# A change to a kernel

A Trainium2 kernel in raw Bass. Each change is traced through the code before it is run; then its result is given, and at the end why.

## The inputs

From the reference program:

~~~python
D_MODEL = 1024
BATCH = 1
SEQ = 512
DEPTH = 2
DEC_BATCH = 8
DEC_SEQ = 16
PAST_LEN = 512
CHUNK = 64
D_FF = 2816
N_HEADS = 8
N_KV_HEADS = 2
HEAD_DIM = 64
GROUP = N_HEADS // N_KV_HEADS
WINDOW = 128
WIN_CHUNKS = WINDOW // CHUNK
ATT_SCALE = HEAD_DIM ** -0.5
ATT_WIDTH = N_HEADS * HEAD_DIM
KV_WIDTH = N_KV_HEADS * HEAD_DIM
POOL_WIDTH = 256
POOL_WINDOWS = (2, 4, 8, 16)
N_POOL_GROUPS = 4
POOL_GROUP = POOL_WIDTH // N_POOL_GROUPS
POOL_HIST = 15
CONV_WIDTH = 256
CONV_K = 3
CONV_HIST = CONV_K - 1
N_BRANCH = 3
MIX_WIDTH = POOL_WIDTH + ATT_WIDTH + CONV_WIDTH
IN_WIDTH = POOL_WIDTH + ATT_WIDTH + 2 * KV_WIDTH + 3 * CONV_WIDTH + N_BRANCH * D_MODEL
N_NORMS = 6
RMS_EPS = 1e-6
kernel_name = "hybrid_streaming_pool_swa_conv_step"
_drawn_inputs = setup_inputs
def setup_inputs(seed: int = 0) -> dict:
    key = jax.random.key(seed)
    ks = jax.random.split(key, 24)
    f32 = jnp.float32
    def nrm(k, shape, scale):
        return jax.random.normal(k, shape, f32) * scale
    kv_rows = min(WINDOW, PAST_LEN)
    return {
        "x_prompt": nrm(ks[0], (BATCH, SEQ, D_MODEL), 1.0),
        "x_sample": nrm(ks[1], (DEC_BATCH, DEC_SEQ, D_MODEL), 1.0),
        "state_pool": nrm(ks[2], (DEPTH, DEC_BATCH, POOL_HIST, POOL_WIDTH), 1.0),
        "state_conv": nrm(ks[3], (DEPTH, DEC_BATCH, CONV_HIST, CONV_WIDTH), 1.0),
        "cache_k": nrm(ks[4], (DEPTH, DEC_BATCH, kv_rows, N_KV_HEADS, HEAD_DIM), 1.0),
        "cache_v": nrm(ks[5], (DEPTH, DEC_BATCH, kv_rows, N_KV_HEADS, HEAD_DIM), 1.0),
        "norm_g": 1.0 + nrm(ks[6], (DEPTH, N_NORMS, D_MODEL), 0.02),
        "ffn1_w_gate": nrm(ks[7], (DEPTH, D_MODEL, D_FF), D_MODEL ** -0.5),
        "ffn1_w_up": nrm(ks[8], (DEPTH, D_MODEL, D_FF), D_MODEL ** -0.5),
        "ffn1_w_down": nrm(ks[9], (DEPTH, D_FF, D_MODEL), D_FF ** -0.5),
        "w_in": nrm(ks[10], (DEPTH, D_MODEL, IN_WIDTH), D_MODEL ** -0.5),
        "b_gate": nrm(ks[11], (DEPTH, N_BRANCH * D_MODEL), 0.02),
        "w_pool": nrm(ks[12], (DEPTH, N_POOL_GROUPS, POOL_GROUP, POOL_GROUP), POOL_GROUP ** -0.5),
        "pool_scale": 1.0 + nrm(ks[13], (DEPTH, POOL_WIDTH), 0.02),
        "sinks": nrm(ks[14], (DEPTH, N_HEADS), 0.5),
        "w_conv": nrm(ks[15], (DEPTH, CONV_K, CONV_WIDTH), CONV_K ** -0.5),
        "w_branch": nrm(ks[16], (DEPTH, MIX_WIDTH, D_MODEL), POOL_WIDTH ** -0.5),
        "w_out": nrm(ks[17], (DEPTH, D_MODEL, D_MODEL), D_MODEL ** -0.5),
        "ffn2_w_gate": nrm(ks[18], (DEPTH, D_MODEL, D_FF), D_MODEL ** -0.5),
        "ffn2_w_up": nrm(ks[19], (DEPTH, D_MODEL, D_FF), D_MODEL ** -0.5),
        "ffn2_w_down": nrm(ks[20], (DEPTH, D_FF, D_MODEL), D_FF ** -0.5),
    }
def setup_inputs(seed=0):
    import zlib
    import numpy as np
    out = dict(_drawn_inputs(seed))
    spreads = {}
    factors = {'b_gate': 6.921, 'pool_scale': 4.25, 'sinks': 8.0}
    for name, (base, spread) in spreads.items():
        noise = np.random.default_rng([zlib.crc32(name.encode()), seed]).standard_normal(out[name].shape)
        drawn = base * np.exp(spread * noise) if base else spread * noise
        out[name] = __import__('jax').numpy.asarray(drawn.astype(out[name].dtype))
    for name, factor in factors.items():
        out[name] = (out[name] * factor).astype(out[name].dtype)
    return out
~~~

## The kernel

This version passes the check below. Parts that the changes do not touch are left out, as marked.

~~~python
from contextlib import ExitStack
import numpy as np
import concourse.bass as bass
import concourse.mybir as mybir
F32 = mybir.dt.float32
F32R = mybir.dt.float32r
ALU = mybir.AluOpType
ACT = mybir.ActivationFunctionType
AX = mybir.AxisListType.X
ds = bass.ds
P = 128
D = 1024
SEQ, DEC_B, DEC_T = 512, 8, 16
DEPTH = 2
NT = SEQ + DEC_B * DEC_T
HT = NT // 2
HP = SEQ - HT
KD = D // P
FF = 2816
NF = FF // P
FG = NF // 2
CHUNK, HD, NH, NKV = 64, 64, 8, 2
NG = NH // NKV
WIN = 128
# ... lines 25 to 31 left out
FFN_PAIRS = 2 * (FG + KD // 2)
# ... lines 33 to 35 left out
MIX_GROUPS = 4 * MIX_PROJ + 12 * KD + 2 * KD
GROUPS = 8 * FFN_PAIRS + MIX_GROUPS
FFN_PAIR0 = (0, FFN_PAIRS + MIX_PAIRS)
FFN_GROUP0 = (0, 4 * FFN_PAIRS + MIX_GROUPS)
MIX_PAIR0, MIX_GROUP0 = FFN_PAIRS, 4 * FFN_PAIRS
LOADS = 4
PC_G, PC_BG, PC_PS, PC_WC = 0, 48, 72, 74
# ... lines 43 to 53 stand in the diff
def trunk_kernel(nc, x_prompt, x_sample, state_pool, state_conv, cache_k, cache_v, norm_g, ffn1_w_gate,
                 ffn1_w_up, ffn1_w_down, w_in, b_gate, w_pool, pool_scale, sinks, w_conv, w_branch, w_out,
                 ffn2_w_gate, ffn2_w_up, ffn2_w_down, c_ident, c_ones, c_count,
# ... lines 57 to 59 left out
    with ctx:
# ... lines 61 to 68 left out
        def own(name, cols, dt=F32):
            return view(name, cols, take(4 * cols), dt)
        TB = 4 * NT
        at_h, at_x, at_mid, at_y = take(KD * TB), take(2 * KD * TB), take(24 * TB), take(KD * TB)
        h = view("h", KD * NT, at_h)
        x_hi = view("x_hi", KD * NT, at_x, F32R)
        x_lo = view("x_lo", KD * NT, at_x + KD * TB, F32R)
# ... lines 76 to 81 left out
        rows = view("rows", 5 * D, at_mid)
# ... lines 83 to 98 left out
        w_hi = [own(f"w_hi{s}", FG * P, F32R) for s in range(2)]
        w_lo = [own(f"w_lo{s}", FG * P, F32R) for s in range(2)]
# ... lines 101 to 103 left out
        up = [view(f"up{s}", HT, at_tmp + 4 * HT * (4 + s)) for s in range(2)]
        mid = [view(f"mid{s}", HT, at_tmp + 4 * HT * (6 + s)) for s in range(2)]
        sig = [view(f"sig{s}", HT, at_tmp + 4 * HT * (2 + s)) for s in range(6)]
        PB = 4 * (WIN + 1) + 4
        prob = [view(f"prob{s}", PB, at_tmp + 4 * PB * s) for s in range(3)]
# ... lines 109 to 117 stand in the diff
        assert 32 * P + 4 * PE_W <= 6 * 4 * HT
        inv_x = [own(f"inv_x{s}", HT) for s in range(2)]
        xv = [own(f"xv{s}", HT) for s in range(2)]
        k_s = own("k_s", DEC_B * KEYS_S)
        at_vs = take(4 * DEC_B * P)
# ... lines 123 to 126 left out
        prm_rows = view("prm_rows", DEPTH * P, at_kr)
# ... lines 128 to 132 left out
        wp_now = own("wp_now", 2 * P)
        ident, ones = own("ident", P), own("ones", P)
        count = own("count", 2 * 17)
        prm = own("prm", DEPTH * NPC)
        sink_p, sink_s = own("sink_p", DEPTH * 4), own("sink_s", DEPTH)
# ... lines 138 to 143 stand in the diff
        ps = ctx.enter_context(nc.psum_tensor("ps", [P, 8, 512], F32))
        BY, BX = (4, 5), (6, 7)
        def sem(name):
            return ctx.enter_context(nc.semaphore(name))
        raw_loaded = [sem("raw_loaded0"), sem("raw_loaded1")]
        w_hi_made = sem("w_hi_made")
        w_split = sem("w_split")
        group_done = sem("group_done")
        evac = sem("evac")
        silu_done = sem("silu_done")
        mid_made = sem("mid_made")
        mid_hi_made = sem("mid_hi_made")
# ... lines 156 to 164 stand in the diff
        sig_done = sem("sig_done")
        merged = sem("merged")
# ... lines 167 to 176 left out
        new_rows_made = sem("new_rows_made")
        d_made = sem("d_made")
# ... lines 179 to 189 stand in the diff
        class Own:
            def __init__(self, eng, sem_):
                self.eng, self.sem, self.base, self.n, self.outer = eng, sem_, 0, 0, []
            def inc(self, ins):
                ins.then_inc(self.sem, 1)
                self.n += 1
            def wait(self, back=0):
                self.eng.wait_ge(self.sem, self.base + self.n - back)
# ... lines 198 to 200 left out
            def end(self, times):
# ... lines 202 to 204 left out
        def tile(t, k, hf=None):
            return t[:, k * NT:(k + 1) * NT] if hf is None else t[:, k * NT + hf * HT:k * NT + hf * HT + HT]
        def at_tile(t, k, hf):
            return t[:, ds(k * NT + hf * HT, HT)]
        def bank(b, n=HT):
            return ps[:, b, 0:n]
# ... lines 211 to 222 left out
        def q_parts(j, hf):
            pr = q_t[:, 0:NG * SEQ].rearrange("p (c j t) -> p c j t", j=NG, t=CHUNK)[:, :, j]
            if hf == 0:
                return [(pr[:, 0:HT // CHUNK], slice(0, HT), HT // CHUNK)]
            sm = q_t[:, NG * SEQ:].rearrange("p (b j t) -> p b j t", j=NG, t=DEC_T)[:, :, j]
            return [(pr[:, HT // CHUNK:], slice(0, HP), HP // CHUNK), (sm, slice(HP, HT), DEC_B)]
        def cut(ap, sl, b):
            ap = ap[:, sl]
# ... lines 231 to 244 stand in the diff
            for hd in range(NH):
                out.append((sink_s[DEC_T * hd:DEC_T * hd + DEC_T, :],
                            sinks.rearrange("l h -> h l")[hd:hd + 1].to_broadcast([DEC_T, DEPTH])))
            for q in range(2):
                dst = wp[HD * q:HD * q + HD, :].rearrange("p (a q c) -> p a q c", q=2, c=HD)[:, :, q, :]
                out.append((dst, w_pool.rearrange("l (t q) c d -> q c (l t) d", q=2)[q]))
            return out
# ... lines 252 to 260 stand in the diff
                assert len(parts) == LOADS
                for dst, src in parts:
                    sp.dma_start(dst, src).then_inc(raw_loaded[slot], 16)
            def columns(w, l, row0, nk, col, slot):
                src = w[ds(l, 1)].rearrange("a (k p) c -> p (a k) c", p=P)[:, row0 // P:row0 // P + nk, :]
# ... lines 266 to 271 left out
            def q_columns(l, j, slot):
                src = w_in[ds(l, 1)].rearrange("a (k p) c -> p (a k) c", p=P)
# ... lines 274 to 280 left out
            def branch_rows(l, m, slot):
                src = w_branch[ds(l, 1)].rearrange("a r c -> (a r) c")[:, ds(m * P, P)]
# ... lines 283 to 290 left out
            def ffn(n, l, first):
                for g in range(2):
                    pair = l * PAIRS + FFN_PAIR0[n] + (FG + KD // 2) * g
                    with sp.Fori(1 if first and g == 0 else 0, FG) as f:
                        gate_up(pair + f, n, l, f + g * FG)
# ... lines 296 to 302 stand in the diff
                load(pair, 0, columns(w_in, l, 0, KD, COL_K, 0))
                load(pair, 1, columns(w_in, l, 0, KD, COL_V, 1))
# ... lines 305 to 321 left out
            for b in range(5):
                sp.wait_ge(out_act, b + 1)
                sp.wait_ge(out_dve, b + 1)
                dst = o_yp[0, b * P:(b + 1) * P, :] if b < 4 else o_ys.rearrange("b t d -> (b t) d")
                sp.dma_start(dst, rows[:, b * D:(b + 1) * D]).then_inc(y_stored, 16)
            sp.wait_ge(y_stored, 16 * 5)
        @block.tensor
        def _(pe):
            def dots(out, w, s, k0, x, ks, hf, first, last):
                xh, xl = x
                for n, (kw, kx) in enumerate(ks):
                    wh, wl = (t[s][:, kw * P:(kw + 1) * P] for t in (w_hi, w_lo))
                    pe.matmul(out, wh, tile(xh, kx, hf), start=first and n == 0, stop=False)
# ... lines 335 to 374 stand in the diff
                    g = l * GROUPS + FFN_GROUP0[n] + 4 * (FG + KD // 2) * fg
                    if fg == 0:
                        first_pair(pair, g, seam)
# ... lines 378 to 393 left out
            def turn(dst, src, n=P):
                return pe.transpose(dst, src, ident[0:n, 0:n])
            def att_scores(l, i):
                kind, c, w = steps_of(i)
                if i == 0:
                    pe.wait_ge(evac, l * GROUPS + MIX_GROUP0 + 12 + 4)
                    pe.wait_ge(turned_out, 4 * l + 4)
                if i >= 2:
                    pe.wait_ge(exp_in, l * ATT_STEPS + i - 1)
# ... lines 403 to 421 left out
            def att_turn(l, i):
                _, _, w = steps_of(i)
                pe.wait_ge(probs_made, l * ATT_STEPS + i + 1)
                if i >= 1:
                    pe.wait_ge(prob_t_made, l * ATT_STEPS + i)
                alone(pe)
                pr = prob[i % 3][:, 0:4 * (w + 1)].rearrange("p (a k) -> p a k", k=w + 1)
                for a in range(4):
                    mm = turn(ps[0:w, 6, a * P:a * P + P], pr[:, a, 0:w])
                mm.then_inc(probs_turned, 1)
            def att_values(l, i):
                kind, c, w = steps_of(i)
                pe.wait_ge(prob_t_made, l * ATT_STEPS + i + 1)
                if i >= 1:
                    pe.wait_ge(att_ready, l * ATT_STEPS + i)
                alone(pe)
                pt = prob_t[i % 2]
                for g in range(2):
                    hs = slice(HD * g, HD * g + HD)
                    if kind == "p":
                        mm = pe.matmul(ps[hs, 7, 0:2 * P], v_win[0:w, c * P + HD * g:c * P + HD * g + HD],
                                       pt[0:w, 2 * P * g:2 * P * g + 2 * P], start=True, stop=True)
                    else:
                        for j in range(4):
                            o = (c + j) * P + HD * g
                            mm = pe.matmul(ps[hs, 7, j * HD:j * HD + HD], v_s[0:w, o:o + HD],
                                           pt[0:w, j * P + HD * g:j * P + HD * g + HD], start=True, stop=True)
                mm.then_inc(att_done, 1)
            def mixer(l, seam):
                pair, g = l * PAIRS + MIX_PAIR0, l * GROUPS + MIX_GROUP0
                x = (x_hi, x_lo)
# ... lines 453 to 459 stand in the diff
                    turn(ps[:, 4, 240 + 16 * t:256 + 16 * t], sc_raw[0:16, t * P:t * P + P], 16)
                for t in range(4):
                    mm = turn(ps[:, 5, t * P:t * P + P], k_raw[:, t * P:t * P + P])
                mm.then_inc(turned, 1)
                group(pair + 1, g + 5, 1, 1, x, K8, 0)
                pe.wait_ge(evac, g + 8)
                alone(pe)
                for c in range(8):
                    lo, w = max(0, c - 1) * CHUNK, CHUNK if c == 0 else WIN
                    mm = turn(ps[0:w, 6 + c // 4, (c % 4) * P:(c % 4) * P + P], v_t[:, lo:lo + w])
                mm.then_inc(turned, 1)
# ... lines 471 to 475 left out
                turn(ps[:, 4, 2 * P:3 * P], v_t[:, SEQ:NT]).then_inc(turned, 1)
                group(pair + 2, g + 8, 0, 0, x, K8, 0)
                pe.wait_ge(turned_out, 4 * l + 2)
                for b in range(DEC_B):
                    mm = turn(ps[0:DEC_T, 6 + b // 4, (b % 4) * P:(b % 4) * P + P],
                              v_t[:, SEQ + DEC_T * b:SEQ + DEC_T * b + DEC_T])
                mm.then_inc(turned, 1)
# ... lines 483 to 485 left out
                for i in range(16):
# ... lines 487 to 492 left out
                    if i == 14:
                        pe.wait_ge(d_made, l + 1)
                        pe.wait_ge(att_ready, (l + 1) * ATT_STEPS)
                        for t in range(2):
                            for hf in range(2):
                                mm = pe.matmul(bank(4 + 2 * t + hf), wp_of(l, t), tile(d_pool, t, hf), start=True, stop=True)
# ... lines 499 to 506 left out
                for t in range(4):
                    mm = turn(ps[:, 5, t * P:t * P + P], new_rows[:, t * P:t * P + P])
                mm.then_inc(turned, 1)
                pe.wait_ge(att_ready, (l + 1) * ATT_STEPS)
# ... lines 511 to 524 left out
                for q in range(4):
                    if q % 2 == 0:
                        pe.wait_ge(mg_ready, 2 * KD * l + 2 * KD - 1 + q // 2)
                    group(po, go + q, q % 2, q, mg, K8, q // 2)
                with pe.Fori(1, KD // 2 - 1) as i:
                    pair_groups(po + i, go + 4 * i, mg, K8)
# ... lines 531 to 567 stand in the diff
            def stage(pair, s, nk, used):
                act.wait_ge(raw_loaded[s], 16 * LOADS * (pair + 1))
                if used is not None:
                    act.wait_ge(group_done, used)
                act.activation(w_hi[s][:, 0:nk * P], raw[s][:, 0:nk * P], ACT.Copy).then_inc(w_hi_made, 1)
            def square(src, q, waits):
                pos, base_q = q
                for s_, v in waits:
                    act.wait_ge(s_, v)
                act.wait_ge(sq_added, base_q + pos + 1)
                if waits:
                    alone(act)
                act.activation(sq[pos % 2][:, :], src, ACT.Square).then_inc(sq_made, 1)
            def x_tile(j, n, gl, gn, base_q, pos):
                k, hf = j % KD, j // KD
                act.wait_ge(h_ready, 16 * n + j + 1)
# ... lines 584 to 611 stand in the diff
                    g = l * GROUPS + FFN_GROUP0[n] + 4 * (FG + KD // 2) * fg
                    unit = l * 8 * FG + n * 4 * FG + fg * 2 * FG
                    def hidden(f, nk):
                        pf, gf, uf = pair + f, g + 4 * f, unit + 2 * f
                        act.wait_ge(evac, gf + 5)
# ... lines 617 to 619 left out
                        act.activation(at_tile(mid_hi, f, 0), mid[0][:, :], ACT.Copy).then_inc(mid_hi_made, 1)
                        stage(pf + 1, 0, nk, gf + 3)
                        act.wait_ge(evac, gf + 7)
# ... lines 623 to 626 left out
                        act.activation(at_tile(mid_hi, f, 1), mid[1][:, :], ACT.Copy).then_inc(mid_hi_made, 1)
# ... lines 628 to 643 left out
            def copy(dst, src):
                return act.activation(dst, src, ACT.Copy)
# ... lines 646 to 765 left out
                return (d3[:, :, t0:t0 + 4 * DEC_T].rearrange("p j (b t) -> p b j t", b=4),
                        ps[:, 7, 0:2 * P].rearrange("p (b j t) -> p b j t", b=4, j=NG))
# ... lines 768 to 799 stand in the diff
                act.dma_start(sc_raw[0:16, :], state_conv[ds(l, 1)].rearrange("a b t c -> (a b t) c")).then_inc(state_in, 16)
                ck = cache_k[ds(l, 1), :, CHUNK:].rearrange("a (i e) r h d -> (a e) r i (h d)", e=2)
                for e in range(2):
                    act.dma_start(k_raw[CHUNK * e:CHUNK * e + CHUNK, :].rearrange("p (i c) -> p i c", c=P), ck[e]).then_inc(state_in, 16)
                act.dma_start(v_s[DEC_T:KEYS_S, :].rearrange("p (b c) -> p b c", c=P),
                              cache_v[ds(l, 1), :, CHUNK:].rearrange("a b r h d -> r (a b) (h d)")).then_inc(state_in, 16)
# ... lines 806 to 810 left out
                ffn(1, l, 3 * l + 2, (l + 1) % DEPTH, 0)
                act.wait_ge(stored, 16 * STORES * (l + 1))
# ... lines 813 to 819 stand in the diff
            def stage(pair, s, nk):
# ... lines 821 to 848 stand in the diff
                if add:
                    dve.wait_ge(evac, g + q + 4)
                    dve.tensor_tensor(dst, bank(q), dst, ALU.add).then_inc(evac, 1)
# ... lines 852 to 877 stand in the diff
                    g = l * GROUPS + FFN_GROUP0[n] + 4 * (FG + KD // 2) * fg
                    unit = l * 8 * FG + n * 4 * FG + fg * 2 * FG
                    def hidden(f, nk, first=False):
# ... lines 881 to 887 stand in the diff
                                stage(pf + 1, 0, nk)
                            dve.wait_ge(group_done, gf + 2 * hf + 2)
                            dve.tensor_tensor(up[hf][:, :], bank(2 * hf + 1), inv_x[hf][:, :], ALU.mult).then_inc(evac, 1)
                            if hf == 1:
                                stage(pf + 1, 1, nk)
                            dve.wait_ge(evac, gf + 2 * hf + 6)
                            dve.wait_ge(silu_done, uf + hf + 1)
                            dve.wait_ge(mid_split, uf + hf + 1)
                            dve.tensor_tensor(mid[hf][:, :], silu[hf][:, :], up[hf][:, :], ALU.mult).then_inc(mid_made, 1)
# ... lines 897 to 933 left out
            def soften_b(l, i):
# ... lines 935 to 940 left out
                own_.wait()
                dve.tensor_tensor(e3[:, :, 0:w], e3[:, :, 0:w],
                                  rden[:, :].rearrange("p (a o) -> p a o", o=1).to_broadcast([P, 4, w]),
                                  ALU.mult).then_inc(probs_made, 1)
            def att_low(l, t):
# ... lines 946 to 952 left out
                dve.wait_ge(att_hi, l * ATT_STEPS + t + 1)
                src = ps[:, 7, 0:2 * P]
                srcs = [src.rearrange("p (j t) -> p j t", j=NG)] if kind == "p" else \
                    [src[:, HD * b:HD * b + HD].rearrange("p (j t) -> p j t", j=NG) for b in range(4)]
                for lo, hi, s_ in zip(v(br_lo), v(br_hi), srcs):
                    ins = dve.tensor_tensor(lo, s_, f32(hi), ALU.subtract)
                ins.then_inc(att_ready, 1)
# ... lines 960 to 963 left out
            def pool_low(l):
                for q in range(4):
                    t, hf = q // 2, q % 2
                    dve.wait_ge(pool_hi, 4 * l + q + 1)
                    dve.scalar_tensor_tensor(out=tile(br_lo, t, hf), in0=bank(4 + 2 * t + hf), scalar=pcol(l, PC_PS + t),
                                             in1=f32(tile(br_hi, t, hf)), op0=ALU.mult, op1=ALU.subtract).then_inc(pool_ready, 1)
            def mixer(l, sm):
# ... lines 971 to 977 stand in the diff
                    if pq == 0:
                        ins = take_scaled((k_t, v_t)[q % 2][:, hf * HT:hf * HT + HT], q, hf)
                    else:
                        for dst, sl, b in q_parts(2 * (pq - 1) + q % 2, hf):
                            ins = take_scaled(dst, q, hf, sl, b)
                    ins.then_inc(evac, 1)
# ... lines 984 to 986 left out
                for i in range(16):
# ... lines 988 to 997 left out
                    dve.wait_ge(group_done, gi + 1)
                    if i < 4:
                        for dst, sl, b in ext_parts(p_ext, q % 2, PH, PE_W, hf):
                            ins = take_scaled(dst, q, hf, sl, b)
                        ins.then_inc(evac, 1)
                    elif i < 12 and q % 2 == 0:
                        take_scaled(xv[hf][:, :], q, hf).then_inc(evac, 1)
                    elif i < 12:
                        own_.inc(take_scaled(tb[hf][:, :], q, hf))
                        own_.wait()
                        dve.wait_ge(evac, gi + 4)
                        for dst, sl, b in ext_parts(c_ext, (i - 4) // 4, CH_, CE_W, hf):
                            ins = dve.tensor_tensor(dst, cut(tb[hf], sl, b), cut(xv[hf], sl, b), ALU.mult)
# ... lines 1011 to 1087 left out
            dve.memset(eps1[:, :], EPS)
            dve.memset(eps4[:, :], 4 * EPS)
# ... lines 1090 to 1107 stand in the diff
                mixer(l, 3 * l + 1)
                ffn(1, l, 3 * l + 2, (l + 1) % DEPTH, 0)
# ... lines 1110 to 1116 stand in the diff
            def add_square(acc, q, pos):
                pool.wait_ge(sq_made, q + pos + 1)
# ... lines 1119 to 1125 stand in the diff
                q = SQUARES * (n + 1)
                for i, (what, j) in enumerate(SEAM_SQ):
                    add_square(acc_y[j // 2] if what == "y" else acc_x[j // KD], q, 12 + i)
                clear(acc_y[0], 4 * (n + 1))
# ... lines 1130 to 1132 left out
                own_.wait()
# ... lines 1134 to 1146 left out
            def mixer(l, sm):
# ... lines 1148 to 1152 left out
                own_.wait()
                pool.wait_ge(turned_out, 4 * l + 1)
                pool.wait_ge(evac, g + 12 + 8)
# ... lines 1156 to 1253 left out
~~~

## The check

Each version is built for the chip and then run in the instruction-level simulator with its race detector on. The run must end, and the outputs must be finite and agree with the reference within bounds. A version can fail by a data race, a semaphore race, a deadlock, NaN or inf, wrong values, a read of memory that it has not written, or a refusal by the build. The simulator fills memory that was never written with NaN and refuses most reads of bytes that still belong to an earlier tile. The race detector takes semaphore waits and drains, with what follows from them, as order. Queue order serves between TensorE's matmuls and transposes, except in the row-tile case below; on another engine it does not order a compute instruction's write after an earlier compute instruction's read, whatever the distance. It also counts as data races, when nothing orders them, two engines on one PSUM bank and 32-partition quadrant, reads included; two matmuls from different row tiles of one tiling mode into one bank and quadrant; and two Pool instructions in which different Q7 cores both read or both write the same 16 partitions, the cores being counted from each operand's start partition. A wait on an engine's compute instruction covers its earlier compute instructions. Most reads of SBUF or PSUM bytes last written under another tensor's name are refused, padding included.

## Change 1, to the kernel above

~~~diff
--- before.py
+++ after.py
@@ -43,11 +43,12 @@
 NPC = 80
 PE_W, CE_W = PH + SEQ + DEC_B * (PH + DEC_T), CH_ + SEQ + DEC_B * (CH_ + DEC_T)
 ATT_STEPS = SEQ // CHUNK + 2
-STATS = 4
+ST = 4
+SP_ = HT // ST
 KV_STORES = 2 + 2 * DEC_B
 STORES = 4 + 2 * DEC_B
-CONST_DMAS = 3 + DEPTH * 4 + 2 + DEC_B + 2
-DVE_STEPS = 3 * 16 + 4 * ATT_STEPS + 4 + 2 * KD
+CONST_DMAS = 1 + 2 + DEC_B + 2
+DVE_STEPS = 3 * 20 + 4 * ATT_STEPS + 4 + 2 * KD
 POOL_STEPS = 3 * 4 + 3 + 8 + 2 + 6
 SQUARES = 32
 SEAM_SQ = [("y", 0), ("y", 1), ("y", 2), ("x", 0), ("x", 1), ("x", 2), ("y", 3)] + [("x", j) for j in range(3, 16)]
@@ -109,9 +110,9 @@
         prob_t = [view(f"prob_t{s}", 4 * P, at_tmp + 12 * PB + 16 * P * s) for s in range(2)]
         assert 12 * PB + 32 * P <= 8 * 4 * HT + 256
         at_seam = take(12 * 4 * HT)
-        sq, root, inv_y, acc_y, acc_x, tb = (
+        sq, diag, low, acc_y, acc_x, tb = (
             [view(f"{n}{s}", HT, at_seam + 4 * HT * (2 * i + s)) for s in range(2)]
-            for i, n in enumerate(("sq", "root", "inv_y", "acc_y", "acc_x", "tb")))
+            for i, n in enumerate(("sq", "diag", "low", "acc_y", "acc_x", "tb")))
         tb.append(own("tb2", HT))
         v_win = view("v_win", 8 * P, at_seam)
         win_v = view("win_v", PE_W, at_seam + 32 * P)
@@ -138,6 +139,7 @@
         sink_s4 = own("sink_s4", DEPTH * 4)
         row_max, neg, den, rden = own("row_max", 4), own("neg", 4), own("den", 4), own("rden", 4)
         wc_now = own("wc_now", 6)
+        root, inv = own("root", 4 * ST), own("inv", 4 * ST)
         eps1, eps4 = own("eps1", 1), own("eps4", 1)
         assert cursor[0] <= nc.sbuf_usable_end, (cursor[0], nc.sbuf_usable_end)
         ctx.enter_context(nc.sbuf_tensor("arena", [P, (cursor[0] - nc.sbuf_base) // 4 - 1], F32))
@@ -156,9 +158,11 @@
         mid_split = sem("mid_split")
         sq_made = sem("sq_made")
         sq_added = sem("sq_added")
-        stat_done = sem("stat_done")
+        sum_done = sem("sum_done")
         root_made = sem("root_made")
         inv_made = sem("inv_made")
+        spread_done = sem("spread_done")
+        inv_x_made = sem("inv_x_made")
         h_ready = sem("h_ready")
         x_hi_made = sem("x_hi_made")
         x_ready = sem("x_ready")
@@ -179,11 +183,12 @@
         z_made = sem("z_made")
         pool_done, pool_hi, pool_ready = sem("pool_done"), sem("pool_hi"), sem("pool_ready")
         conv_made, conv_hi, conv_ready = sem("conv_made"), sem("conv_hi"), sem("conv_ready")
-        state_in, const_in, x_in = sem("state_in"), sem("const_in"), sem("x_in")
+        state_in, const_in, ident_in, prm_in = sem("state_in"), sem("const_in"), sem("ident_in"), sem("prm_in")
+        x_in = [sem(f"x_in{b}") for b in range(5)]
         stored, kv_stored, y_stored = sem("stored"), sem("kv_stored"), sem("y_stored")
         zeroed, consts_made = sem("zeroed"), sem("consts_made")
         passed = sem("passed")
-        x_turned, x_copied = sem("x_turned"), sem("x_copied")
+        x_turned, prm_turned = sem("x_turned"), sem("prm_turned")
         out_turned, out_act, out_dve = sem("out_turned"), sem("out_act"), sem("out_dve")
         def alone(eng):
             eng.sem_inc(passed, 1)
@@ -231,14 +236,17 @@
             return ap if b is None else ap.rearrange("p (b t) -> p b t", b=b)
         def steps_of(i):
             return ("p", i, CHUNK if i == 0 else WIN) if i < SEQ // CHUNK else ("s", 4 * (i - SEQ // CHUNK), KEYS_S)
-        def const_loads():
-            out = [(ident[:, :], c_ident), (ones[:, :], c_ones), (count[:, :], c_count)]
+        def prm_loads():
+            out = []
             for l in range(DEPTH):
                 dst = prm_rows[:, l * P:(l + 1) * P]
                 out += [(dst[PC_G:PC_BG], norm_g[l].rearrange("n (k p) -> (n k) p", p=P)),
                         (dst[PC_BG:PC_PS], b_gate[l].rearrange("(k p) -> k p", p=P)),
                         (dst[PC_PS:PC_WC], pool_scale[l].rearrange("(k p) -> k p", p=P)),
                         (dst[PC_WC:NPC], w_conv[l].rearrange("j (k p) -> (j k) p", p=P))]
+            return out
+        def const_loads():
+            out = [(count[:, :], c_count)]
             for e in range(2):
                 out.append((sink_p[HD * e:HD * e + HD, :].rearrange("p (l a) -> p l a", l=DEPTH),
                             sinks.rearrange("l (a e) -> e l a", e=2)[e:e + 1].to_broadcast([HD, DEPTH, 4])))
@@ -252,9 +260,9 @@
         block = ctx.enter_context(nc.Block())
         @block.sync
         def _(sp):
-            for b in range(4):
-                sp.dma_start(rows[:, b * D:(b + 1) * D], x_prompt[0, b * P:(b + 1) * P, :]).then_inc(x_in, 16)
-            sp.dma_start(rows[:, 4 * D:5 * D], x_sample.rearrange("b t d -> (b t) d")).then_inc(x_in, 16)
+            def x_rows(b):
+                src = x_prompt[0, b * P:(b + 1) * P, :] if b < 4 else x_sample.rearrange("b t d -> (b t) d")
+                sp.dma_start(rows[:, b * D:(b + 1) * D], src).then_inc(x_in[b], 16)
             def load(pair, slot, parts):
                 sp.wait_ge(w_split, 2 * pair + slot + 1)
                 alone(sp)
@@ -296,7 +304,11 @@
                     with sp.Fori(0, KD // 2) as i:
                         for s in range(2):
                             load(pair + FG + i, s, columns(w_ffn[n][2], l, g * FG * P, FG, (2 * i + s) * P, s))
+            for b in range(3):
+                x_rows(b)
             gate_up(0, 0, 0, 0)
+            for b in range(3, 5):
+                x_rows(b)
             with sp.Fori(0, DEPTH) as l:
                 ffn(0, l, True)
                 pair = l * PAIRS + MIX_PAIR0
@@ -335,40 +347,67 @@
                     pe.matmul(out, wh, tile(xl, kx, hf), start=False, stop=False)
                     mm = pe.matmul(out, wl, tile(xh, kx, hf), start=False, stop=last and n == len(ks) - 1)
                 return mm
-            def stat(acc, b, squares):
+            def sums(acc, b, squares):
                 pe.wait_ge(sq_added, squares)
-                pe.matmul(bank(b), ones[:, :], acc[:, :], start=True, stop=True).then_inc(stat_done, 1)
-            def group(pair, g, s, b, x, ks, hf, ready=None, insert=None):
+                for c in range(ST):
+                    mm = pe.matmul(ps[0:SP_, b, c:c + 1], acc[:, c * SP_:(c + 1) * SP_], ones[:, 0:1], start=True, stop=True)
+                mm.then_inc(sum_done, 1)
+            def spread(b, index):
+                pe.wait_ge(inv_made, index + 1)
+                pe.matmul(bank(b), ones[0:SP_, :], diag[index % 2][0:SP_, :], start=True, stop=True).then_inc(spread_done, 1)
+            def group(pair, g, s, b, x, ks, hf, inserts=()):
                 pe.wait_ge(w_split, 2 * pair + s + 3)
                 pe.wait_ge(evac, g + 1)
-                cuts = [ks[i:i + 1] for i in range(len(ks))] if ready is not None else [ks[:4], ks[4:]]
-                if insert is None and ready is None:
-                    cuts = [ks]
-                for i, part in enumerate(cuts):
-                    if ready is not None:
-                        pe.wait_ge(ready[0], ready[1] + i)
-                    mm = dots(bank(b), (w_hi, w_lo), s, 0, x, part, hf, i == 0, i == len(cuts) - 1)
-                    if insert is not None and i == (3 if ready is not None else 0):
-                        insert()
-                mm.then_inc(group_done, 1)
+                cuts = [0] + [n for n, _ in inserts] + [len(ks)]
+                for i, (a, z) in enumerate(zip(cuts, cuts[1:])):
+                    if z > a:
+                        mm = dots(bank(b), (w_hi, w_lo), s, 0, x, ks[a:z], hf, a == 0, z == len(ks))
+                        if z == len(ks):
+                            mm.then_inc(group_done, 1)
+                    if i < len(inserts):
+                        inserts[i][1]()
             K8 = [(k, k) for k in range(KD)]
             KF = [(k, k) for k in range(FG)]
-            def pair_groups(pair, g, x, ks, ready=None, inserts=(None,) * 4):
+            def pair_groups(pair, g, x, ks):
                 for q in range(4):
-                    hf = q // 2
-                    rd = None if ready is None else ready[hf] if q % 2 == 0 else None
-                    group(pair, g + q, q % 2, q, x, ks, hf, rd, inserts[q])
+                    group(pair, g + q, q % 2, q, x, ks, q // 2)
             def first_pair(pair, g, n):
-                base_sq = SQUARES * n + 2
-                pair_groups(pair, g, (x_hi, x_lo), K8,
-                            ready=((x_ready, 16 * n + 1), (x_ready, 16 * n + 9)),
-                            inserts=(lambda: stat(acc_y[1], BY[1], base_sq + 19),
-                                     lambda: stat(acc_x[0], BX[0], base_sq + 24),
-                                     None,
-                                     lambda: stat(acc_x[1], BX[1], base_sq + 32)))
+                sq0 = SQUARES * n + 2
+                stands = {
+                    (0, "hi", 0, 5): lambda: sums(acc_y[1], BY[1], sq0 + 19),
+                    (0, "hi", 1, 5): lambda: spread(BY[1], 4 * n + 1),
+                    (0, "lo", 0, 0): lambda: sums(acc_x[0], BX[0], sq0 + 24),
+                    (1, "hi", 0, 1): lambda: spread(BX[0], 4 * n + 2),
+                    (1, "lo", 0, 0): lambda: sums(acc_x[1], BX[1], sq0 + 32),
+                }
+                for hf in range(2):
+                    for part in ("hi", "lo"):
+                        for s in range(2):
+                            out = bank(2 * hf + s)
+                            if part == "hi":
+                                pe.wait_ge(w_split, 2 * pair + s + 3)
+                                pe.wait_ge(evac, g + 2 * hf + s + 1)
+                            for k in range(KD):
+                                if (hf, part, s, k) in stands:
+                                    stands[hf, part, s, k]()
+                                wh, wl = (t[s][:, k * P:(k + 1) * P] for t in (w_hi, w_lo))
+                                if part == "hi":
+                                    if s == 0:
+                                        pe.wait_ge(x_hi_made, 16 * n + 8 * hf + k + 1)
+                                    pe.matmul(out, wh, tile(x_hi, k, hf), start=k == 0, stop=False)
+                                    pe.matmul(out, wl, tile(x_hi, k, hf), start=False, stop=False)
+                                else:
+                                    if s == 0:
+                                        pe.wait_ge(x_ready, 16 * n + 8 * hf + k + 1)
+                                    mm = pe.matmul(out, wh, tile(x_lo, k, hf), start=False, stop=k == KD - 1)
+                            if part == "lo":
+                                mm.then_inc(group_done, 1)
+                spread(BX[1], 4 * n + 3)
             def last_pair(pair, g, n, x, ks):
-                pair_groups(pair, g, x, ks,
-                            inserts=(None, None, lambda: stat(acc_y[0], BY[0], SQUARES * (n + 1) + 2 + 14), None))
+                for q in range(4):
+                    group(pair, g + q, q % 2, q, x, ks, q // 2, () if q != 2 else (
+                        (5, lambda: sums(acc_y[0], BY[0], SQUARES * (n + 1) + 2 + 14)),
+                        (min(len(ks), 9), lambda: spread(BY[0], 4 * (n + 1)))))
             def ffn(n, l, seam):
                 for fg in range(2):
                     pair = l * PAIRS + FFN_PAIR0[n] + (FG + KD // 2) * fg
@@ -453,7 +492,7 @@
                 first_pair(pair, g, seam)
                 group(pair + 1, g + 4, 0, 0, x, K8, 0)
                 pe.wait_ge(state_in, 80 * l + 80)
-                pe.wait_ge(root_made, 4 * seam + 4)
+                pe.wait_ge(inv_x_made, 2 * seam + 2)
                 for t in range(2):
                     turn(ps[:, 4, 120 * t:120 * t + 120], sp_raw[0:120, t * P:t * P + P], 120)
                 for t in range(2):
@@ -531,37 +570,51 @@
                 last_pair(po + KD // 2 - 1, go + 2 * KD - 4, seam, mg, K8)
             def wp_of(l, t):
                 return wp_now[:, t * P:(t + 1) * P]
-            pe.wait_ge(const_in, CONST_DMAS * 16)
-            pe.nop().then_inc(stat_done, 1)
+            pe.nop().then_inc(sum_done, 1)
+            pe.nop().then_inc(spread_done, 1)
+            pe.wait_ge(ident_in, 32)
+            pe.wait_ge(prm_in, 16 * 4 * DEPTH)
             for t in range(DEPTH):
-                mm = turn(ps[:, 0, t * NPC:t * NPC + NPC], prm_rows[0:NPC, t * P:t * P + P], NPC)
-            mm.then_inc(x_turned, 1)
-            pe.wait_ge(x_in, 16 * 5)
-            for k in range(KD):
-                if k >= 3:
-                    pe.wait_ge(x_copied, 2 * k - 4)
-                for b in range(5):
-                    mm = turn(ps[:, 2 + 2 * (k % 3) + b // 4, (b % 4) * P:(b % 4) * P + P], rows[:, b * D + k * P:b * D + k * P + P])
-                mm.then_inc(x_turned, 1)
-            pe.wait_ge(x_copied, 2 * KD)
+                mm = turn(ps[:, t, 384:384 + NPC], prm_rows[0:NPC, t * P:t * P + P], NPC)
+            mm.then_inc(prm_turned, 1)
+            pe.wait_ge(consts_made, 1)
+            for bs, waits in (((0, 1, 2), False), ((3, 4), True)):
+                for b in bs:
+                    pe.wait_ge(x_in[b], 16)
+                for k in range(KD):
+                    if waits:
+                        pe.wait_ge(h_ready, k + 1)
+                    for n, b in enumerate(bs):
+                        mm = turn(ps[:, k, n * P:(n + 1) * P], rows[:, b * D + k * P:b * D + k * P + P])
+                    mm.then_inc(x_turned, 1)
+            pe.wait_ge(h_ready, 2 * KD)
             pe.wait_ge(zeroed, 1)
             with pe.Fori(0, DEPTH) as l:
                 ffn(0, l, 3 * l)
                 mixer(l, 3 * l + 1)
                 ffn(1, l, 3 * l + 2)
-            end = SQUARES * 3 * DEPTH + 2
-            stat(acc_y[1], BY[1], end + 19)
-            stat(acc_x[0], BX[0], end + 24)
-            stat(acc_x[1], BX[1], end + 32)
-            pe.wait_ge(root_made, 4 * 3 * DEPTH + 4)
-            pe.wait_ge(h_ready, 16 * (3 * DEPTH + 1))
-            for b in range(5):
-                if b >= 4:
-                    pe.wait_ge(out_act, b - 3)
-                    pe.wait_ge(out_dve, b - 3)
+            def out_rows(b):
+                if b >= 3:
+                    pe.wait_ge(out_act, b - 2)
+                    pe.wait_ge(out_dve, b - 2)
                 for k in range(KD):
-                    mm = turn(ps[:, 2 * (b % 4) + k // 4, (k % 4) * P:(k % 4) * P + P], h[:, k * NT + b * P:k * NT + b * P + P])
+                    mm = turn(ps[:, (0, 2, 6)[b % 3] + k // 4, (k % 4) * P:(k % 4) * P + P],
+                              h[:, k * NT + b * P:k * NT + b * P + P])
                 mm.then_inc(out_turned, 1)
+            last = 3 * DEPTH
+            sums(acc_y[1], BY[1], SQUARES * last + 2 + 19)
+            spread(BY[1], 4 * last + 1)
+            sums(acc_x[0], BX[0], SQUARES * last + 2 + 24)
+            spread(BX[0], 4 * last + 2)
+            pe.wait_ge(evac, 4 + DEPTH * GROUPS)
+            out_rows(0)
+            out_rows(1)
+            pe.wait_ge(h_ready, 16 * (last + 1))
+            sums(acc_x[1], BX[1], SQUARES * last + 2 + 32)
+            spread(BX[1], 4 * last + 3)
+            pe.wait_ge(inv_x_made, 2 * last + 2)
+            for b in range(2, 5):
+                out_rows(b)
         @block.scalar
         def _(act):
             own_ = Own(act, act_step)
@@ -584,28 +637,35 @@
                 alone(act)
                 act.activation(tile(x_hi, k, hf), tile(h, k, hf), ACT.Copy, scale=gcol(gl, gn, k)).then_inc(x_hi_made, 1)
                 square(tile(h, k, hf), (pos, base_q), ())
-            def roots(b, hf, s_index, four):
-                act.wait_ge(stat_done, s_index + 1)
-                act.activation(root[hf][:, :], bank(b), ACT.Sqrt, scale=(4.0 if four else 1.0) / D,
-                               bias=(eps4 if four else eps1)[:, 0:1]).then_inc(root_made, 1)
+            def roots(b, n, r, four):
+                act.wait_ge(sum_done, 4 * (n + 1) + r + 1)
+                act.activation(root[0:SP_, ST * r:ST * r + ST], ps[0:SP_, b, 0:ST], ACT.Sqrt,
+                               scale=(4.0 if four else 1.0) / D,
+                               bias=(eps4 if four else eps1)[0:SP_, 0:1]).then_inc(root_made, 1)
+            def keep_inv_x(hf, n):
+                act.wait_ge(spread_done, 4 * (n + 1) + 2 + hf + 1)
+                act.activation(inv_x[hf][:, :], bank(BX[hf]), ACT.Copy).then_inc(inv_x_made, 1)
             def seam(n, y, pair, g, four, gl, gn):
                 base_q = SQUARES * (n + 1)
                 pos = 12
                 for what, j in SEAM_SQ:
                     if what == "y":
                         if j == 2:
-                            roots(BY[0], 0, 4 * (n + 1), four)
+                            roots(BY[0], n, 0, four)
                             stage(pair + 1, 0, KD, g + 3)
                         square(tile(y, KD - 2 + j % 2, j // 2), (pos, base_q), ((evac, g + j + 5),))
                         if j == 3:
                             stage(pair + 1, 1, KD, g + 4)
                     else:
                         if j == 8:
-                            roots(BY[1], 1, 4 * (n + 1) + 1, four)
+                            roots(BY[1], n, 1, four)
+                            roots(BX[0], n, 2, False)
+                        if j == 12:
+                            keep_inv_x(0, n)
                         x_tile(j, n + 1, gl, gn, base_q, pos)
                     pos += 1
-                roots(BX[0], 0, 4 * (n + 1) + 2, False)
-                roots(BX[1], 1, 4 * (n + 1) + 3, False)
+                roots(BX[1], n, 3, False)
+                keep_inv_x(1, n)
             def ffn(n, l, sm, gl, gn):
                 for fg in range(2):
                     pair = l * PAIRS + FFN_PAIR0[n] + (FG + KD // 2) * fg
@@ -768,32 +828,33 @@
             def conv_round(l, q):
                 act.wait_ge(conv_made, 4 * l + q + 1)
                 copy(tile(br_hi, 6 + q % 2, q // 2), xv[q % 2][:, :]).then_inc(conv_hi, 1)
-            n_const = 0
-            for dst, src in const_loads():
+            for dst, src in ((ident, c_ident), (ones, c_ones)):
+                act.dma_start(dst[:, :], src).then_inc(ident_in, 16)
+            for dst, src in prm_loads():
+                act.dma_start(dst, src).then_inc(prm_in, 16)
+            loads = const_loads()
+            assert len(loads) == CONST_DMAS
+            for dst, src in loads:
                 act.dma_start(dst, src, allow_slow_non_contiguous=True).then_inc(const_in, 16)
-                n_const += 1
-            assert n_const == CONST_DMAS
-            act.wait_ge(const_in, 16 * CONST_DMAS)
-            act.wait_ge(zeroed, 1)
-            act.wait_ge(x_turned, 1)
-            copy(prm[:, :], ps[:, 0, 0:DEPTH * NPC]).then_inc(consts_made, 1)
-            for k in range(KD):
-                act.wait_ge(x_turned, k + 2)
-                b0 = 2 + 2 * (k % 3)
-                copy(h[:, k * NT:k * NT + 512], ps[:, b0, :]).then_inc(x_copied, 1)
-                copy(h[:, k * NT + 512:(k + 1) * NT], ps[:, b0 + 1, 0:NT - 512]).then_inc(x_copied, 1)
-            act.wait_ge(consts_made, 1)
-            act.wait_ge(x_copied, 2 * KD)
-            act.nop().then_inc(h_ready, 16)
             act.nop().then_inc(sq_made, 16)
             act.nop().then_inc(root_made, 2)
             act.nop().then_inc(sig_done, 2)
-            stage(0, 0, KD, None)
-            stage(0, 1, KD, None)
+            act.wait_ge(prm_turned, 1)
+            for t in range(DEPTH):
+                ins = copy(prm[:, t * NPC:(t + 1) * NPC], ps[:, t, 384:384 + NPC])
+            ins.then_inc(consts_made, 1)
+            act.wait_ge(consts_made, 1)
             for j in range(16):
                 x_tile(j, 0, 0, 0, 0, 16 + j)
-            roots(BX[0], 0, 2, False)
-            roots(BX[1], 1, 3, False)
+                if j == 3:
+                    stage(0, 0, KD, None)
+                    stage(0, 1, KD, None)
+            act.wait_ge(zeroed, 1)
+            roots(BX[0], -1, 2, False)
+            keep_inv_x(0, -1)
+            roots(BX[1], -1, 3, False)
+            keep_inv_x(1, -1)
+            act.wait_ge(const_in, 16 * CONST_DMAS)
             with act.Fori(0, DEPTH) as l:
                 own_.loop(l, 1)
                 act.dma_start(sp_raw[0:120, :], state_pool[ds(l, 1)].rearrange("a b t c -> (a b t) c")).then_inc(state_in, 16)
@@ -813,7 +874,7 @@
                 own_.end(DEPTH)
             for b in range(5):
                 act.wait_ge(out_turned, b + 1)
-                copy(rows[:, b * D:b * D + 512], ps[:, 2 * (b % 4), :]).then_inc(out_act, 1)
+                copy(rows[:, b * D:b * D + 512], ps[:, (0, 2, 6)[b % 3], :]).then_inc(out_act, 1)
         @block.vector
         def _(dve):
             own_ = Own(dve, dve_step)
@@ -821,28 +882,33 @@
                 dve.wait_ge(w_hi_made, 2 * pair + s + 1)
                 dve.tensor_tensor(w_lo[s][:, 0:nk * P], raw[s][:, 0:nk * P], f32(w_hi[s][:, 0:nk * P]),
                                   ALU.subtract).then_inc(w_split, 1)
-            def inverse(dst, hf, s_index):
-                dve.wait_ge(root_made, s_index + 1)
-                dve.reciprocal(dst[hf][:, :], root[hf][:, :]).then_inc(inv_made, 1)
+            def inverse(n, r):
+                a = inv[0:SP_, ST * r:ST * r + ST]
+                dve.wait_ge(root_made, 4 * (n + 1) + r + 1)
+                own_.inc(dve.reciprocal(a, root[0:SP_, ST * r:ST * r + ST]))
+                own_.wait()
+                dve.tensor_tensor(diag[r % 2][0:SP_, :].rearrange("p (c t) -> p c t", c=ST),
+                                  ident[0:SP_, 0:SP_].rearrange("p (o t) -> p o t", o=1).to_broadcast([SP_, ST, SP_]),
+                                  a.rearrange("p (c o) -> p c o", o=1).to_broadcast([SP_, ST, SP_]),
+                                  ALU.mult).then_inc(inv_made, 1)
             def x_low(j, n, gl, gn):
                 k, hf = j % KD, j // KD
                 dve.wait_ge(x_hi_made, 16 * n + j + 1)
                 dve.scalar_tensor_tensor(out=tile(x_lo, k, hf), in0=tile(h, k, hf), scalar=gcol(gl, gn, k),
                                          in1=f32(tile(x_hi, k, hf)), op0=ALU.mult, op1=ALU.subtract).then_inc(x_ready, 1)
-            def x_chain(js, n, y, pl, pn, gl, gn):
+            def new_h(js, n, y, pl, pn):
                 def times_inv(j):
-                    own_.inc(dve.tensor_tensor(tb[j % 3][:, :], tile(y, j % KD, j // KD), inv_y[j // KD][:, :], ALU.mult))
+                    own_.inc(dve.tensor_tensor(tb[j % 3][:, :], tile(y, j % KD, j // KD), bank(BY[j // KD]), ALU.mult))
                 times_inv(js[0])
                 for i, j in enumerate(js):
                     if i + 1 < len(js):
+                        if i >= 1:
+                            dve.wait_ge(h_ready, 16 * n + j)
                         times_inv(js[i + 1])
                     own_.wait(1 if i + 1 < len(js) else 0)
                     k, hf = j % KD, j // KD
                     dve.scalar_tensor_tensor(out=tile(h, k, hf), in0=tb[j % 3][:, :], scalar=gcol(pl, pn, k),
                                              in1=tile(h, k, hf), op0=ALU.mult, op1=ALU.add).then_inc(h_ready, 1)
-                    if i >= 1:
-                        x_low(js[i - 1], n, gl, gn)
-                x_low(js[-1], n, gl, gn)
             def take_y(y, i, q, g, add):
                 dve.wait_ge(group_done, g + q + 1)
                 dst = at_tile(y, 2 * i + q % 2, q // 2)
@@ -852,26 +918,33 @@
                 else:
                     dve.tensor_copy(dst, bank(q)).then_inc(evac, 1)
             def seam(n, y, add, pair, g, pl, pn, gl, gn):
-                a = (n + 1, y, pl, pn, gl, gn)
+                def lows(js):
+                    for j in js:
+                        x_low(j, n + 1, gl, gn)
+                a = (n + 1, y, pl, pn)
                 take_y(y, KD // 2 - 1, 0, g, add)
                 take_y(y, KD // 2 - 1, 1, g, add)
-                inverse(inv_y, 0, 4 * (n + 1))
+                inverse(n, 0)
                 take_y(y, KD // 2 - 1, 2, g, add)
                 stage(pair + 1, 0, KD)
-                dve.wait_ge(inv_made, 4 * (n + 1) + 1)
-                x_chain(range(0, 3), *a)
+                dve.wait_ge(spread_done, 4 * (n + 1) + 1)
+                dve.wait_ge(evac, g + 7)
+                new_h(range(0, 3), *a)
                 take_y(y, KD // 2 - 1, 3, g, add)
                 stage(pair + 1, 1, KD)
+                new_h(range(3, 8), *a)
+                inverse(n, 1)
+                lows(range(0, 8))
+                inverse(n, 2)
+                dve.wait_ge(spread_done, 4 * (n + 1) + 2)
                 dve.wait_ge(evac, g + 8)
-                x_chain(range(3, 8), *a)
-                inverse(inv_y, 1, 4 * (n + 1) + 1)
-                dve.wait_ge(inv_made, 4 * (n + 1) + 2)
-                x_chain(range(8, 16), *a)
-                inverse(inv_x, 0, 4 * (n + 1) + 2)
-                dve.wait_ge(inv_made, 4 * (n + 1) + 3)
-            def second_inverse(n):
-                inverse(inv_x, 1, 4 * (n + 1) + 3)
-                dve.wait_ge(inv_made, 4 * (n + 1) + 4)
+                new_h(range(8, 16), *a)
+                lows(range(8, 12))
+                inverse(n, 3)
+                lows(range(12, 16))
+                dve.wait_ge(inv_x_made, 2 * (n + 1) + 1)
+            def second_half(n):
+                dve.wait_ge(inv_x_made, 2 * (n + 1) + 2)
             def ffn(n, l, sm, gl, gn):
                 for fg in range(2):
                     pair = l * PAIRS + FFN_PAIR0[n] + (FG + KD // 2) * fg
@@ -881,7 +954,7 @@
                         pf, gf, uf = pair + f, g + 4 * f, unit + 2 * f
                         for hf in range(2):
                             if hf == 1 and first:
-                                second_inverse(sm - 1)
+                                second_half(sm - 1)
                             dve.wait_ge(group_done, gf + 2 * hf + 1)
                             dve.tensor_tensor(scaled[hf][:, :], bank(2 * hf), inv_x[hf][:, :], ALU.mult).then_inc(evac, 1)
                             if hf == 1:
@@ -971,7 +1044,7 @@
                 pair, g = l * PAIRS + MIX_PAIR0, l * GROUPS + MIX_GROUP0
                 for i in range(12):
                     if i == 2:
-                        second_inverse(sm - 1)
+                        second_half(sm - 1)
                     pq, q = i // 4, i % 4
                     hf = q // 2
                     dve.wait_ge(group_done, g + i + 1)
@@ -1090,18 +1163,30 @@
             dve.nop().then_inc(w_split, 2)
             dve.nop().then_inc(evac, 4)
             dve.nop().then_inc(inv_made, 2)
+            for d in diag:
+                dve.memset(d[:, :], 0.0)
+            for k in range(KD):
+                dve.wait_ge(x_turned, k + 1)
+                dve.tensor_copy(h[:, k * NT:k * NT + 3 * P], ps[:, k, 0:3 * P]).then_inc(h_ready, 1)
+            for j in range(4):
+                x_low(j, 0, 0, 0)
+            stage(0, 0, KD)
+            stage(0, 1, KD)
+            for j in range(4, 8):
+                x_low(j, 0, 0, 0)
+            for k in range(KD):
+                dve.wait_ge(x_turned, KD + k + 1)
+                dve.tensor_copy(h[:, k * NT + 3 * P:(k + 1) * NT], ps[:, k, 0:2 * P]).then_inc(h_ready, 1)
             dve.wait_ge(const_in, 16 * CONST_DMAS)
             for q in range(4):
                 ins = dve.tensor_copy(sink_s4[:, :].rearrange("p (l a) -> p l a", a=4)[:, :, q], sink_s[:, :])
             ins.then_inc(zeroed, 1)
-            dve.wait_ge(zeroed, 1)
-            stage(0, 0, KD)
-            stage(0, 1, KD)
-            dve.wait_ge(h_ready, 16)
-            for j in range(16):
+            dve.wait_ge(ident_in, 32)
+            for j in range(8, 16):
                 x_low(j, 0, 0, 0)
-            inverse(inv_x, 0, 2)
-            dve.wait_ge(inv_made, 3)
+            inverse(-1, 2)
+            inverse(-1, 3)
+            dve.wait_ge(inv_x_made, 1)
             with dve.Fori(0, DEPTH) as l:
                 own_.loop(l, DVE_STEPS)
                 ffn(0, l, 3 * l, l, 2)
@@ -1110,7 +1195,7 @@
                 own_.end(DEPTH)
             for b in range(5):
                 dve.wait_ge(out_turned, b + 1)
-                dve.tensor_copy(rows[:, b * D + 512:(b + 1) * D], ps[:, 2 * (b % 4) + 1, :]).then_inc(out_dve, 1)
+                dve.tensor_copy(rows[:, b * D + 512:(b + 1) * D], ps[:, (0, 2, 6)[b % 3] + 1, :]).then_inc(out_dve, 1)
         @block.gpsimd
         def _(pool):
             own_ = Own(pool, pool_step)
@@ -1119,7 +1204,7 @@
                 pool.wait_ge(sq_added, q + pos + 2)
                 pool.tensor_tensor(acc[:, :], acc[:, :], sq[pos % 2][:, :], ALU.add).then_inc(sq_added, 1)
             def clear(acc, s_index):
-                pool.wait_ge(stat_done, s_index + 1)
+                pool.wait_ge(sum_done, s_index + 1)
                 alone(pool)
                 own_.inc(pool.memset(acc[:, :], 0.0))
             def seam(n):
~~~

### Trace

**Step 1, the diff in order.**
- Constants: ST=4, SP_=HT/4=80, CONST_DMAS=13, DVE_STEPS uses 3*20.
- Views: `root` and `inv_y` leave the seam area; `diag` and `low` take their slots. `root` and `inv` become own [P,16] tensors.
- Semaphores: `stat_done` becomes `sum_done`; new ones are `spread_done`, `inv_x_made`, `ident_in`, `prm_in`, `x_in[5]`, `prm_turned`.
- Constant loads split in two. Sync interleaves the row loads with the first weights.
- TensorE: `sums`, `spread`, the new `group`, `first_pair`, `last_pair`, startup and output (banks 0/2/6).
- Mixer guard: `inv_x_made` in place of `root_made`.
- ScalarE: small `roots`, `keep_inv_x`, new seam order, startup.
- VectorE: `inverse`, `new_h`, split lows, startup writing h.
- Pool: clears wait on `sum_done`.

**Step 2, constant counts.** `const_loads` holds count 1, sink_p 2, sink_s 8 and wp 2, which is 13 = 1+2+8+2. `prm_loads` has 4 per layer, so 8, and TensorE waits 128. `ident_in` gets 32. Each wait is for the full total. The DVE steps per seam are 16 `times_inv` plus 4 reciprocals, 20 in all.

**Step 3, operand shapes.** `sums` takes acc[:, 80c:80c+80] as stationary and ones[:,0:1] as moving, giving 80 partitions by 1 column. Four start=True matmuls write distinct columns of one bank; clearing bits leaves data alone, as the Trainium skill's PSUM page says, and none accumulates. `spread` contracts 80 partitions into 128x320 fp32, which is 1280 bytes, inside one bank. In `inverse`, ident as [80,4,80] times inv as [80,4,80] fills all 320 columns of diag rows 0..79. All its operands start at partition 0. `times_inv` has a single PSUM input, which is legal for VectorE.

**Step 4, counters from the start.** `sum_done`: nop 1, acc_y[1] 2, acc_x[0] 3, acc_x[1] 4. `roots(…, -1, 2)` waits 3 and r=3 waits 4. `spread_done` runs the same way; `keep_inv_x(0,-1)` waits 3 and (1,-1) waits 4. `inv_made`: nop 2, then 3 and 4. For seam 0, sums r=0 brings `sum_done` to 5 and `roots` waits 4*1+0+1=5. At last=6, spread indices 25, 26 and 27 wait for 26, 27 and 28, which inverse r=1,2,3 of n=5 produce.

**Step 5, does the first spread read unwritten diag?** `spread(BY[1], 1)` needs only `inv_made` 2, given by a nop before the memsets. TensorE has by then passed `h_ready` 16, incremented by VectorE copies issued after the memsets, and a wait covers earlier instructions. So diag[1] is zero and visible. The later write by `inverse(-1,3)` waits `root_made` 4, which follows `sum_done` 4, after that spread in TensorE order.

**Step 6, reuse of diag.** inverse(n,0) writes diag[0], last read by spread 4n+2; VectorE waited `inv_x_made` for half 0, which follows it. inverse(n,1) writes diag[1]; `second_half` covered spread 4n+3. inverse(n,2) follows the wait `spread_done` 4(n+1)+1. inverse(n,3) follows 4(n+1)+2. v_win overlays diag, but its source turns come after `first_pair` on TensorE, including its closing spread.

**Step 7, can the new `first_pair` deadlock?** Unroll seam n. ScalarE squares y0 and y1; TensorE sums bank 4 inside group q=2 at k=5, before needing any inverse. Root, inverse(n,0), then the spread at k=9 (FF) or after k=8 (mixer). With K8 the cuts are [0,5,8,8]; the empty last piece is skipped and `group_done` is incremented once.

VectorE writes h 0..2, ScalarE does x0..x2 and y3 after `evac` g+8, supplied by take 3. Both stage. VectorE writes h 3..7, ScalarE reaches x7 and enters roots(BY[1]). TensorE's sum stands at hi,0,5 and its square pos 18 is earlier than x5. inverse(n,1) frees the spread at hi,1,5. TensorE then reaches the bank 6 sum before its first `x_ready` wait, needing pos 23, x7. roots(BX[0]) follows, and VectorE after lows 0..7 runs inverse(n,2).

Half 1: h 8..15 need only spread r=1. x8..x11 precede `keep_inv_x(0)`; the spread at (1,hi,0,1) needs x8 and inverse(n,2), both available. The bank 7 sum comes before half 1's `x_ready` waits, so inverse(n,3), placed before lows 12..15, can finish. No cycle.

**Step 8, the tb ring.** In `new_h`, `times_inv(j+1)` overwrites tb last read by tile j-2. The wait `h_ready` 16n+j covers tile j-1. The i=0 case is unwaited: at js=3 it writes tb[1], read by tile 1. Between stands VectorE's second stage, whose `w_hi_made` follows ScalarE's x2, which waited for h 2. At js=8, tb[0] was read by tile 6; inverse(n,1) waited on a root issued after x7. Both are ordered.

**Step 9, is y complete?** `evac` g+7 covers takes 0,1,2 before half 0; g+8 covers take 3 before half 1.

**Step 10, PSUM banks.** VectorE now reads banks 4 and 5 directly. Bank 4 is read in h 0..7 while TensorE uses 0..3, 5 and 6. Bank 5 is read in h 8..15 while TensorE uses 2, 3, 6 and 7. The mixer's turns into 4 and 5 wait `inv_x_made` 2*seam+2, incremented after ScalarE's x15, which needed every h tile. That also frees 6 and 7 from ScalarE.

**Step 11, inv_x.** ScalarE overwrites inv_x in the seam; VectorE's last scaled reads precede its h increments, which ScalarE waited for. Readers wait 2(n+1)+1 and +2.

**Step 12, startup.** prm lands at columns 384..463 of banks 0 and 1; ScalarE copies it, then `consts_made` releases TensorE to write 0..383. VectorE copies h 0..383 per k; TensorE waits `h_ready` k+1 before refilling bank k, and the second copies write 384..639. x_tile 8+k waits 9+k, and half 1 starts at 320, partly from the first copy. Gains reach VectorE through `x_hi_made`. eps reaches ScalarE through `zeroed`.

`zeroed` now comes after x_low 4..7, which needs ScalarE squares and thus Pool's `sq_added`. Whether Pool's startup waits on `zeroed` stands in left-out lines; nothing printed says so. Its reads of count in the mixer are ordered through `evac` g+20 at least.

**Step 13, output.** After the bank 6 spread, `evac` 4+DEPTH*GROUPS frees banks 0..3. Rows 0 and 1 use h columns 0..255, all half 0, ready since square x7. Row 2 in banks 6/7 waits `inv_x_made` 2*last+2. Rows 3 and 4 reuse 0/1 and 2/3 after `out_act`/`out_dve` 1 and 2. The readers use the same (0,2,6) map.

**Step 14, remaining.** prm_rows shares k_raw's address; ScalarE waited `prm_turned` before its state DMAs. `root` and `inv` add 128 bytes; the space total cannot be formed. `Own.loop` with two pre-loop increments rests on left-out lines.

**Step 15, weighing.** No printed line leads to a failure. The riskiest new access is VectorE's direct read of banks 4 and 5 while TensorE runs `first_pair`; `pe.wait_ge(inv_x_made, 2 * seam + 2)` and the bank split close it. The remaining doubt is the unseen Pool startup and `Own.loop`. The forecast is a pass.

Verdict before the run: it passes the check (chance of passing: 79 in 100).

### Result

The version passed the check.

## Why change 1 passed

A near version failed with a data race:

~~~text
PsumBankConflict: PSUM bank conflict (core 0): Activation READ(ps) and the earlier PE WRITE(ps) both use PSUM bank 0, partitions 0-31, and nothing orders them: the earlier instruction is PE instruction #28 and engine Activation is only synchronized with PE instructions through #2.
Prior Instruction I-1318 :  PE Matmult out=[dt.float32@ps_set+128:[[4096, 128], [1, 128]]] in=[dt.float32@ident_124_set:[[128, 128], [1, 128]], dt.float32@rows_58_set+4096:[[5120, 128], [1, 128]]] start_tensor_calc=True stop_tensor_calc=True is_transpose=True tile_size=(128, 128) tile_position=(0, 0)  update:S[x_turned]++1
[cut]
~~~

From that version to this one:

~~~diff
--- before.py
+++ after.py
@@ -578,4 +578,5 @@
                 mm = turn(ps[:, t, 384:384 + NPC], prm_rows[0:NPC, t * P:t * P + P], NPC)
             mm.then_inc(prm_turned, 1)
+            pe.wait_ge(consts_made, 1)
             for bs, waits in (((0, 1, 2), False), ((3, 4), True)):
                 for b in bs:
~~~

At startup ScalarE copies the transposed parameters out of PSUM with `copy(prm[:, t * NPC:(t + 1) * NPC], ps[:, t, 384:384 + NPC])`. TensorE then writes x transposes into `ps[:, k, n * P:(n + 1) * P]`. For k=0 and k=1 these share banks 0 and 1 with the copies. Columns 384 to 463 never overlap columns 0 to 383. The check and the PSUM skill page nevertheless forbid two engines on one bank and quadrant, whatever the address. `pe.wait_ge(consts_made, 1)` holds TensorE until both copies have finished.

The near version lacks only that line. Its message names a TensorE write at `ps_set+128` from `rows_58_set+4096`. Counted in elements, that is b=4, n=1, k=0 of the second pass. Two parameter turns, 24 first-pass turns and two more make PE instruction #28. Activation was ordered only through #2, which matches `prm_turned` after two turns. The read's own text is cut. It is likely the t=0 parameter copy, the only printed ScalarE read of bank 0 at startup. The second pass's `h_ready` waits come from VectorE copies and do not order ScalarE.

On a chip. No chip run of this version is shown, and a pass in the simulator leaves that open.

The trace in hindsight. The forecast was right. Step 12 decided it: it names columns 384..463 of banks 0 and 1 and closes them with `consts_made`. Step 15 ranked the direct reads of banks 4 and 5 as riskier; the near run failed at startup instead.

Step 10 is false in "Bank 5 is read in h 8..15 while TensorE uses 2, 3, 6 and 7". Half 0's lo products in banks 0 and 1 can also run then, and the bank 7 sum needs square x15, so it comes after those reads. Bank 5 stays free, so the conclusion holds. The step also counts bank 6 among the banks in use while h 0..7 are made. The bank 6 sum needs square x7, which waits for h 7, so it too comes after the reads of bank 4.

The pass settles the doubts of steps 12 and 14 on Pool's startup, `Own.loop` and space, for the simulator. Those rested on left-out lines.

To carry over. When a startup rewrite packs small results into spare columns of PSUM banks that another engine's work soon reuses, check for a wait on the reader's completion before the next write to that bank, since disjoint columns do not separate two engines in one bank and quadrant.
